# A change to a kernel

A Trainium2 kernel in Tile. Each change is traced through the code before it is run; then its result is given, and at the end why.

## The inputs

From the reference program:

~~~python
D_MODEL = 1024
BATCH = 1
SEQ = 256
DEPTH = 2
HEAD_DIM = 64
NSA_HEADS = 8
NSA_KV_HEADS = 2
NSA_GROUP = NSA_HEADS // NSA_KV_HEADS
RET_HEADS = 8
CMP_BLOCK = 32
CMP_STRIDE = 16
CMP_HIDDEN = 256
SEL_BLOCK = 64
N_SELECT = 16
N_LOCAL_SEL = 2
WINDOW = 512
Q_BLOCK = 128
RET_CHUNK = 128
D_FF = 3584
N_EXPERTS = 8
TOP_K = 2
PLE_DIM = 256
EPS = 1e-6
NEG_INF = -1e30
BIG = 1e9
N_DENSE = (DEPTH + 1) // 2
N_MOE = DEPTH // 2
NSA_Q_COLS = NSA_HEADS * HEAD_DIM
NSA_KV_COLS = NSA_KV_HEADS * HEAD_DIM
NSA_GATE_COLS = 3 * NSA_HEADS
RET_COLS = RET_HEADS * HEAD_DIM
SPLIT_SIZES = (NSA_Q_COLS,) + (NSA_KV_COLS,) * 6 + (NSA_GATE_COLS,) + (RET_COLS,) * 4
IN_COLS = NSA_Q_COLS + 6 * NSA_KV_COLS + NSA_GATE_COLS + 4 * RET_COLS
MIX_WIDTH = NSA_Q_COLS + RET_COLS
kernel_name = "hybrid_nsa_retention_moe_ple"
_drawn_inputs = setup_inputs
def setup_inputs(seed: int = 0) -> dict:
    key = jax.random.key(seed)
    k = jax.random.split(key, 21)
    nrm = lambda kk, shape, scale: jax.random.normal(kk, shape, jnp.float32) * scale
    gain = lambda kk, shape: 1.0 + 0.01 * jax.random.normal(kk, shape, jnp.float32)
    return {
        "x": nrm(k[0], (BATCH, SEQ, D_MODEL), 1.0),
        "p": nrm(k[1], (DEPTH, BATCH, SEQ, PLE_DIM), 1.0),
        "w_in": nrm(k[2], (DEPTH, D_MODEL, IN_COLS), D_MODEL ** -0.5),
        "w_out": nrm(k[3], (DEPTH, MIX_WIDTH, D_MODEL), MIX_WIDTH ** -0.5),
        "g_mix": gain(k[4], (DEPTH, D_MODEL)),
        "g_ffn": gain(k[5], (DEPTH, D_MODEL)),
        "g_ple": gain(k[6], (DEPTH, D_MODEL)),
        "g_final": gain(k[7], (D_MODEL,)),
        "cmp_pos": nrm(k[8], (DEPTH, 2, CMP_BLOCK, HEAD_DIM), 0.1),
        "cmp_w1": nrm(k[9], (DEPTH, 2, CMP_BLOCK, HEAD_DIM, CMP_HIDDEN), (CMP_BLOCK * HEAD_DIM) ** -0.5),
        "cmp_w2": nrm(k[10], (DEPTH, 2, CMP_HIDDEN, HEAD_DIM), CMP_HIDDEN ** -0.5),
        "ret_gn": gain(k[11], (DEPTH, RET_COLS)),
        "ffn_gate": nrm(k[12], (N_DENSE, D_MODEL, D_FF), D_MODEL ** -0.5),
        "ffn_up": nrm(k[13], (N_DENSE, D_MODEL, D_FF), D_MODEL ** -0.5),
        "ffn_down": nrm(k[14], (N_DENSE, D_FF, D_MODEL), D_FF ** -0.5),
        "moe_router": nrm(k[15], (N_MOE, D_MODEL, N_EXPERTS), D_MODEL ** -0.5),
        "moe_gate": nrm(k[16], (N_MOE, N_EXPERTS, D_MODEL, D_FF), D_MODEL ** -0.5),
        "moe_up": nrm(k[17], (N_MOE, N_EXPERTS, D_MODEL, D_FF), D_MODEL ** -0.5),
        "moe_down": nrm(k[18], (N_MOE, N_EXPERTS, D_FF, D_MODEL), D_FF ** -0.5),
        "ple_proj": nrm(k[19], (DEPTH, PLE_DIM, D_MODEL), PLE_DIM ** -0.5),
        "ple_gate": nrm(k[20], (DEPTH, D_MODEL, D_MODEL), D_MODEL ** -0.5),
    }
def setup_inputs(seed=0):
    import zlib
    import numpy as np
    out = dict(_drawn_inputs(seed))
    spreads = {}
    factors = {'g_ple': 200.0, 'g_final': 188.901, 'ret_gn': 10.033, 'g_ffn': 5.103, 'cmp_pos': 3.239}
    for name, (base, spread) in spreads.items():
        noise = np.random.default_rng([zlib.crc32(name.encode()), seed]).standard_normal(out[name].shape)
        drawn = base * np.exp(spread * noise) if base else spread * noise
        out[name] = __import__('jax').numpy.asarray(drawn.astype(out[name].dtype))
    for name, factor in factors.items():
        out[name] = (out[name] * factor).astype(out[name].dtype)
    return out
~~~

## The kernel

This version passes the check below. Parts that the changes do not touch are left out, as marked.

~~~python
from contextlib import ExitStack, nullcontext
import numpy as np
import concourse.bass as bass
import concourse.tile as tile
from concourse import mybir
from concourse._compat import with_exitstack
F32 = mybir.dt.float32
F32R = mybir.dt.float32r
I32 = mybir.dt.int32
AF = mybir.ActivationFunctionType
ALU = mybir.AluOpType
AX = mybir.AxisListType
S, D, FF, NE, PLE = 256, 1024, 3584, 8, 256
DEPTH = 2
# ... lines 15 to 23 stand in the diff
def slope(g, r):
    return 2.0 ** -(g * 4 + r + 1)
def shape_constants():
    c = {}
    c["ident"] = np.eye(128, dtype=np.float32)
    p = np.arange(128)[:, None]
    k = np.arange(256)[None, :]
    dist = (128 + p - k).astype(np.float64)
    c["dist"] = np.where(dist >= 0, dist, BIG).astype(np.float32)
    qs = np.empty((2, 64, 4), np.float32)
    sl = np.empty((128, 2, 4, 2), np.float32)
    for g in range(2):
        for r in range(4):
            qs[g, :, r] = -0.125 / slope(g, r)
            sl[:, :, r, g] = slope(g, r)
    c["qscale"] = qs.reshape(128, 4)
    c["slopes"] = sl.reshape(128, 16)
    dec = np.empty((128, 2, 4, 256), np.float32)
    n = np.arange(256)[None, :]
    for s in range(2):
        for ch in range(4):
            lg = np.log1p(-2.0 ** (-5.0 - (2 * ch + s)))
            dec[:, s, ch] = np.where(n >= p, np.exp(np.maximum(n - p, 0) * lg), 0.0) / 8.0
    c["decay"] = dec.reshape(128, 2048)
    t = np.arange(256).reshape(2, 128).T[:, :, None]
    n16 = np.arange(16)[None, None, :]
    dc = (t - (16 * n16 + 31)).astype(np.float64)
    ok = (dc >= 0) & (n16 < 15)
    c["cdist"] = np.where(ok, dc, BIG).astype(np.float32).reshape(128, 32)
    c["cmask"] = ok.astype(np.float32).reshape(128, 32)
    comb = np.zeros((4, 2, 16, 2, 16), np.float32)
    for g in range(2):
        for i in range(15):
            comb[:, g, i, g, i] = 1.0
    comb[:, 0, 15, :, :15] = 1.0
    c["comb"] = comb.reshape(128, 32)
    vm = np.zeros((4, 2, 16, 4, 2), np.float32)
    for a in range(4):
        for g in range(2):
            vm[a, g, :, a, g] = 1.0
# ... lines 64 to 73 stand in the diff
    for n in names:
        at[n] = (o, o + small[n].shape[1])
        o = at[n][1]
    return c, at
@with_exitstack
def trunk(ctx: ExitStack, tc: tile.TileContext, a, cst, at, out, stop=None):
    nc = tc.nc
    ctx.enter_context(nc.allow_non_contiguous_dma(reason="strided parameter loads")) if hasattr(
        nc, "allow_non_contiguous_dma") else None
    base = ctx.enter_context(tc.tile_pool(name="base", bufs=1))
    rawp = ctx.enter_context(tc.tile_pool(name="rawp", bufs=RAWS))
    hip = ctx.enter_context(tc.tile_pool(name="hip", bufs=PARTS))
    lop = ctx.enter_context(tc.tile_pool(name="lop", bufs=PARTS))
    nrm = ctx.enter_context(tc.tile_pool(name="nrm", bufs=1))
    small = ctx.enter_context(tc.tile_pool(name="small", bufs=2))
    psw = ctx.enter_context(tc.tile_pool(name="psw", bufs=4, space=bass.MemoryType.PSUM))
    psa = ctx.enter_context(tc.tile_pool(name="psa", bufs=4, space=bass.MemoryType.PSUM))
    def bank(n=512):
        w = psw.tile([128, 512], F32, name="w")
        return w
    def acc():
        w = psa.tile([128, 512], F32, name="acc")
        return w
    h = base.tile([128, NT, D], F32, name="h")
    pack = base.tile([128, cst["pack"].shape[1]], F32, name="pack")
    K = {n: pack[:, o0:o1] for n, (o0, o1) in at.items()}
    K["free"] = pack[:, at["qscale"][0]:at["qscale"][0] + 512]
    ident = K["ident"]
    gT = base.tile([128, 128], F32, name="gT")
    tri = base.tile([128, 2, 128], F32R, name="tri")
    one = small.tile([128, 128], F32, name="diag")
    nc.vector.memset(one, 1.0)
    nc.vector.tensor_copy(tri[:, 1], one)
    ones = tri[:, 1].bitcast(F32)
    rt = base.tile([128, KC, NE], F32, name="rt")
    def residual_in(N):
        for c in HALF:
            nc.sync.dma_start(h[:, 0, c], a["x"][0, 0:128, c])
            N.gains(c)
            if c.start == 0:
                nc.scalar.dma_start(ident, cst["pack"][:, 0:128])
# ... lines 115 to 126 left out
    def transpose_rows(rows):
        pg = bank()
        nc.tensor.transpose(pg[:, 0:128], rows, ident)
        nc.scalar.copy(gT, pg[:, 0:128])
        nc.scalar.copy(tri[:, 0], K["tri"])
    HALF = slice(0, 512), slice(512, 1024)
    marks = {}
# ... lines 134 to 141 left out
    def order(i, before):
        if before is not None:
# ... lines 144 to 147 left out
    def in_order():
        return tc.manual_schedule(engines={getattr(mybir.EngineType, n) for n in ("PE", "Activation", "DVE")})
    def split(raws, shape, behind=()):
        n = shape[0] * shape[1]
        hi = hip.tile([128, 2048], F32R, name="hi")
        lo = lop.tile([128, 2048], F32R, name="lo")
        o = 0
        for j, raw in enumerate(raws):
            c = slice(o, o + raw.shape[1])
            o += raw.shape[1]
            b = behind[j] if j < len(behind) else (None, None)
            order(nc.scalar.copy(hi[:, c], raw), b[0])
            order(nc.vector.tensor_tensor(lo[:, c], raw, hi[:, c].bitcast(F32), op=ALU.subtract), b[1])
        return tuple(x[:, :n].rearrange("p (a b) -> p a b", b=shape[1]) for x in (hi, lo))
# ... lines 162 to 165 left out
    def part(w, kk, cols=slice(None)):
        return pair(w, slice(None), kk, cols)
    def mm3(o, l, r, start, stop, skip=False, behind=None):
        order(nc.tensor.matmul(o, l[0], r[0], start=start, stop=False, skip_group_check=skip), behind)
        nc.tensor.matmul(o, l[0], r[1], start=False, stop=False, skip_group_check=skip)
        nc.tensor.matmul(o, l[1], r[0], start=False, stop=stop, skip_group_check=skip)
    def pair(x, *ix):
        return x[0].__getitem__(ix), x[1].__getitem__(ix)
    def rsqrt(v, n):
        x = small.tile([128, n], F32, name="rs_x", bufs=1)
        y = small.tile([128, n], F32, name="rs_y", bufs=1)
        w = small.tile([128, n], F32, name="rs_w", bufs=1)
        it = small.tile([128, n], I32, name="rs_i", bufs=1)
        nc.vector.tensor_scalar(x, v, EPS, None, op0=ALU.add)
        nc.vector.tensor_scalar(it, x.bitcast(I32), 1, None, op0=ALU.arith_shift_right)
        nc.vector.tensor_scalar(y.bitcast(I32), it, -1.0, float(0x5f3759df), op0=ALU.mult, op1=ALU.add)
        for _ in range(3):
            nc.vector.tensor_tensor(w, y, y, op=ALU.mult)
            nc.vector.scalar_tensor_tensor(w, w, -0.5, x, op0=ALU.mult, op1=ALU.mult)
            nc.vector.scalar_tensor_tensor(y, w, 1.5, y, op0=ALU.add, op1=ALU.mult)
        return y
    class Norm:
        def __init__(self, src, late=(True, True), last=False):
            self.last = last
# ... lines 190 to 193 left out
        def gains(self, c=slice(0, D)):
            n = c.stop - c.start
            nc.sync.dma_start(self.g[:, c], bass.AP(tensor=self.src.tensor, offset=self.src.offset + c.start,
                                                    ap=[[0, 128], [1, n]]))
            return self
        def part(self, t, c):
            if self.x is None:
                self.x = nrm.tile([128, NT, D], F32, name="xn")
            self.due[t].append(c)
            if self.last:
                return
            self.scale(t, c)
            if not self.late[t]:
                self.squares(t)
        def scale(self, t, c):
            marks["x"] = nc.vector.tensor_tensor(self.x[:, t, c], h[:, t, c], self.g[:, c], op=ALU.mult)
        def squares(self, t, behind=None):
            for c in self.due[t]:
                n = len(self.sums[t])
                self.sums[t].append(self.ss[:, t, n:n + 1])
                junk = nrm.tile([128, 512], F32, name="junk")[:, 0:c.stop - c.start]
                order(nc.scalar.activation(junk, h[:, t, c], AF.Square, scale=1.0 / 32.0, accum_out=self.sums[t][n]), behind)
            self.due[t] = []
        def begin(self):
            self.hi = nrm.tile([128, KC, S], F32R, name="xhi")
            self.lo = nrm.tile([128, KC, S], F32R, name="xlo")
            return self.hi, self.lo
        def tile(self, t):
            q = slice(t * 128, (t + 1) * 128)
            for b in range(KC // 4):
                p = bank()
                for j in range(4):
                    k = 4 * b + j
                    nc.tensor.transpose(p[:, j * 128:(j + 1) * 128], self.x[:, t, k * 128:(k + 1) * 128], ident)
                pv = p.rearrange("p (k s) -> p k s", k=4)
                ks = slice(4 * b, 4 * b + 4)
                hi = nc.scalar.copy(self.hi[:, ks, q], pv)
                lo = nc.vector.tensor_tensor(self.lo[:, ks, q], pv, self.hi[:, ks, q].bitcast(F32), op=ALU.subtract)
            return ((hi, lo),) * 2
# ... lines 233 to 251 left out
    def along(rs):
# ... lines 253 to 257 left out
        R = nrm.tile([128, S], F32, name="R")
        nc.vector.tensor_copy(R, p[:, 0:S])
        return R
    def to_pair(pool, src, shape, name, bufs=None):
        hi = pool.tile(shape, F32R, name=name + "h", bufs=bufs)
        lo = pool.tile(shape, F32R, name=name + "l", bufs=bufs)
        nc.scalar.copy(hi, src)
        nc.vector.tensor_tensor(lo, src, hi.bitcast(F32), op=ALU.subtract)
        return hi, lo
    def accumulate(src, nk, lhs, finish, early=(), ready=(), last=None, behind={}):
# ... lines 268 to 273 left out
        def one(t, c, p, u, kk, w):
# ... lines 275 to 311 left out
    def mixer(i, pool, N, after, between, then, first, heads):
# ... lines 313 to 347 left out
        R = along(rs)
# ... lines 349 to 383 left out
        brief = stack.enter_context(tc.tile_pool(name="nsap", bufs=1, reuse_waits="tile"))
# ... lines 385 to 387 left out
        for kv in range(2):
            pu = acc()
            wv = a["cmp_w1"][i, kv].rearrange("(j a) d n -> (a d) j n", a=2)
            for u in range(2):
                raw, v = load(wv[:, 8 * u:8 * u + 8, :], (8, 256))
                for jj in range(8):
                    j = 8 * u + jj
                    ct = j % 4
                    nc.tensor.matmul(pu[32 * ct:32 * ct + 32, 0:256], xsb[:, kv, j, :], v[:, jj, :],
                                     start=(j < 4), stop=(j >= 12), tile_position=(0, 32 * ct),
                                     skip_group_check=True)
# ... lines 399 to 402 left out
        pv = [acc(), acc()]
# ... lines 404 to 409 left out
                nc.tensor.matmul(pt[:, o:o + 32], us[kv][:, c * 128:(c + 1) * 128], K["comb"], start=True, stop=True)
# ... lines 411 to 421 left out
        pc = bank()
# ... lines 423 to 454 left out
        nc.vector.tensor_tensor(lcv, lcv, K["slopes"][:, :, None].to_broadcast([128, 16, 16]), op=ALU.mult)
        nc.vector.tensor_reduce(mc, lcv, axis=AX.X, op=ALU.min)
        nc.vector.tensor_tensor(lcv, lcv, mc[:, :, None].to_broadcast([128, 16, 16]), op=ALU.subtract)
        nc.scalar.activation(lcv, lcv, AF.Exp, scale=-1.0)
# ... lines 459 to 463 left out
        nc.vector.tensor_reduce(sc, lcv, axis=AX.X, op=ALU.add)
# ... lines 465 to 470 left out
        for t in range(NT):
# ... lines 472 to 474 left out
            for bi, br in enumerate((2, 1)):
                for g in range(2):
                    P = brief.tile([128, 4, nk], F32, name="P", bufs=3)
                    mn = small.tile([128, 4], F32, name="mn")
                    sm = small.tile([128, 4], F32, name="sm")
# ... lines 480 to 488 left out
                            nc.vector.tensor_tensor_reduce(P[:, c], plv[:, j], K["dist"][:, 256 - nk:256], slope(g, c),
                                                           3e38, ALU.add, ALU.min, mn[:, c:c + 1])
# ... lines 491 to 497 left out
                    for kc in range(t + 1):
# ... lines 499 to 506 left out
                        nc.tensor.matmul(po[g * 64:(g + 1) * 64, :], vsw[:, kc, br - 1, g * 64:(g + 1) * 64], pT,
                                         start=(bi == 0 and kc == 0), stop=False, tile_position=(0, 64 * g),
                                         skip_group_check=True)
# ... lines 510 to 598 left out
        for t in range(NT):
# ... lines 600 to 605 left out
            for c in range(4):
                nc.tensor.transpose(p[:, c * 128:(c + 1) * 128], cf[:, c * 128:(c + 1) * 128], ident)
            pw = p.rearrange("p (c q) -> p c q", c=4)
            q = slice(t * 128, (t + 1) * 128)
            for c in range(4):
                g = gT[:, 4 * i + c:4 * i + c + 1]
                nc.scalar.activation(mr_[0][:, c, q], pw[:, c], AF.Copy, scale=g)
                marks[f"mr{t}"] = nc.vector.scalar_tensor_tensor(mr_[1][:, c, q], pw[:, c], g, mr_[0][:, c, q].bitcast(F32),
                                                              op0=ALU.mult, op1=ALU.subtract)
        behind[3] = (None, normed), (None, marks["mr0"])
# ... lines 616 to 620 left out
    def dense(i, pool, keep, N, after, first):
# ... lines 622 to 627 left out
        def up(m):
            pb = {}
            for nm in "gu":
                pb[nm] = [bank(), bank()]
                for u in range(2):
# ... lines 633 to 636 left out
                    for c in range(4):
                        o = pb[nm][c // 2][:, (c % 2) * 256:(c % 2 + 1) * 256]
                        for kk in range(4):
                            mm3(o, part(w, kk, slice(c * 128, (c + 1) * 128)),
                                pair(x, slice(None), 4 * u + kk), start=(u == 0 and kk == 0 and c % 2 == 0),
# ... lines 642 to 645 left out
            for c2 in range(2):
                sg = pool.tile([128, 512], F32, name="fs", bufs=2)
                nc.vector.tensor_tensor(sg.rearrange("p (c s) -> p c s", c=2), pb["g"][c2].rearrange("p (c s) -> p c s", c=2),
                                        R[0][:, None, :].to_broadcast([128, 2, S]), op=ALU.mult)
                nc.scalar.activation(sg, sg, AF.Silu)
                pr = pool.tile([128, 512], F32, name="fp", bufs=2)
                nc.vector.tensor_tensor(pr, sg, pb["u"][c2], op=ALU.mult)
                hs.append(to_pair(pool, pr, [128, 512], "fh", bufs=4))
            return hs
        H, rs, R = {}, [], []
        def scales():
            rs.extend(N.factors(t)[0] for t in range(NT))
            R.append(along(rs))
        def lhs(k, t):
            o = (k % 2) * 256 + t * 128
            return pair(H[k // 4][(k // 2) % 2], slice(None), slice(o, o + 128))
        heads = []
        down = accumulate(lambda u: wd[:, 2 * u:2 * u + 2, :], 4 * FCH, lhs, residual(after(), rs),
                          last=lambda: heads.append(gate_of(i, 0)))
        for m in range(FCH):
            H[m] = up(m)
# ... lines 667 to 673 left out
    def ple_proj(i, pool, keep, name="pT", bufs=1, out="pp"):
        pin = nrm.tile([128, NT, PLE], F32, name="junk")
        nc.sync.dma_start(pin, a["p"][i, 0].rearrange("(t p) d -> p t d", p=128))
        pb = bank()
        for c in range(2):
            for t in range(NT):
                nc.tensor.transpose(pb[:, c * 256 + t * 128:c * 256 + (t + 1) * 128],
                                    pin[:, t, c * 128:(c + 1) * 128], ident)
        pT = to_pair(pool, pb, [128, 512], name, bufs)
        w = weights(a["ple_proj"][i].rearrange("(k p) n -> p k n", p=128), (2, 1024))
        pp = keep.tile([128, NT, D], F32, name=out)
        for t in range(NT):
            for n in range(2):
                o = bank()
                for kk in range(2):
                    mm3(o, pair(pT, slice(None), slice(kk * 256 + t * 128, kk * 256 + (t + 1) * 128)),
                        part(w, kk, slice(n * 512, (n + 1) * 512)), start=(kk == 0), stop=(kk == 1))
                nc.scalar.activation(pp[:, t, n * 512:(n + 1) * 512], o, AF.Copy, scale=0.5)
# ... lines 692 to 695 left out
    def ple(i, pool, N, pp, finish_h, after, ready, last, names):
        wg = a["ple_gate"][i].rearrange("(k p) n -> p k n", p=128)
        add = None
        if finish_h:
            ready = [gate_of(i, u) for u in range(2)]
            add = finish_h()
            add(0)
        x = N.begin()
        filled = N.tile(0)
        if add:
            add(1)
# ... lines 707 to 709 left out
        def finish(t, c, p):
            turns.append(turns.pop(0))
            g = pool.tile([128, 512], F32, name=turns[-1])[:, 0:c.stop - c.start]
            marks[f"gate{t}"] = nc.scalar.activation(g, p, AF.Tanh, scale=rs[t][1])
            nc.vector.scalar_tensor_tensor(g, g, 1.0, pp[:, t, c], op0=ALU.add, op1=ALU.mult)
            hs = h[:, t, c]
            nc.vector.tensor_tensor(hs, hs, g, op=ALU.add)
            nxt.part(t, c)
        for _ in accumulate(lambda u: wg[:, 2 * u:2 * u + 2, :], KC,
                            lambda k, t: pair(x, slice(None), k, slice(t * 128, (t + 1) * 128)), finish, early, ready, last,
                            {1: () if finish_h else filled}):
            pass
    def moe(i, pool, N, after, aside):
# ... lines 723 to 726 left out
        gates = pool.tile([128, NT, NE], F32, name="gate")
        pos = pool.tile([128, NT, NE], F32, name="pos")
        ovi = pool.tile([128, 1], I32, name="ovi")
        pl = [acc()[:, 0:NE] for t in range(NT)]
        sel = pool.tile([128, NT, NE], F32R, name="sel")
        lg = pool.tile([128, NT, NE], F32, name="lg")
        tie = K["tie"].rearrange("p (e f) -> p e f", f=NE)
        for t in range(NT):
            xt = []
            for b in range(KC // 4):
                p = bank()
                for j in range(4):
                    k = 4 * b + j
                    nc.tensor.transpose(p[:, j * 128:(j + 1) * 128], N.x[:, t, k * 128:(k + 1) * 128], ident)
                xt.append(pool.tile([128, 4, 128], F32, name=("H0", "H1", "H2", "sm")[2 * t + b]))
                marks["xt"] = nc.scalar.copy(xt[b].rearrange("p j s -> p (j s)"), p)
            for k in range(KC):
                nc.tensor.matmul(pl[t], xt[k // 4][:, k % 4], rt[:, k, :], start=(k == 0), stop=(k == KC - 1))
            rs.append(N.factors(t)[0])
        cmp = pool.tile([128, NT, 3, NE, NE], F32, name="H0")
        for t in range(NT):
            marks["lg"] = nc.vector.tensor_scalar(lg[:, t], pl[t], rs[t], None, op0=ALU.mult)
            c1, c2, rk = cmp[:, t, 0], cmp[:, t, 1], cmp[:, t, 2, 0]
            mine = lg[:, t, :, None].to_broadcast([128, NE, NE])
            other = lg[:, t, None, :].to_broadcast([128, NE, NE])
            nc.vector.tensor_tensor(c1, other, mine, op=ALU.is_gt)
            nc.vector.tensor_tensor(c2, other, mine, op=ALU.is_equal)
            nc.vector.tensor_tensor(c2, c2, tie, op=ALU.mult)
            nc.vector.tensor_tensor(c1, c1, c2, op=ALU.add)
            nc.vector.tensor_reduce(rk, c1, axis=AX.X, op=ALU.add)
            marks["sel"] = nc.vector.tensor_scalar(sel[:, t], rk, 1.5, None, op0=ALU.is_lt)
            pp = bank()[:, 0:NE]
            nc.tensor.matmul(pp, tri[:, 0], sel[:, t], start=True, stop=(t == 0))
            if t:
                nc.tensor.matmul(pp, tri[:, 1], sel[:, 0], start=False, stop=True)
            nc.vector.scalar_tensor_tensor(pos[:, t], pp, 1.0, sel[:, t].bitcast(F32), op0=ALU.add, op1=ALU.mult)
            nc.vector.tensor_scalar(pos[:, t], pos[:, t], -1.0, None, op0=ALU.add)
# ... lines 764 to 770 stand in the diff
            nc.vector.tensor_reduce(mx, lg, axis=AX.X, op=ALU.max)
            nc.vector.tensor_tensor(gate, lg, mx[:, :, None].to_broadcast([128, NT, NE]), op=ALU.subtract)
            nc.scalar.activation(gate, gate, AF.Exp)
            nc.vector.tensor_tensor(gate, gate, sel.bitcast(F32), op=ALU.mult)
            nc.vector.tensor_reduce(mx, gate, axis=AX.X, op=ALU.add)
            nc.vector.reciprocal(mx, mx)
            nc.vector.tensor_tensor(gate, gate, mx[:, :, None].to_broadcast([128, NT, NE]), op=ALU.mult)
        wg, wu, wd = (a[n] for n in ("moe_gate", "moe_up", "moe_down"))
        xp = pool
        def select(g):
# ... lines 781 to 790 stand in the diff
            G[2] = gs = xp.tile([128, 3, 2], F32, name="gs", bufs=2)
            gr = xp.tile([128, NT, GRP + 1], F32, name="gr", bufs=2)
            for t in range(NT):
                nc.vector.tensor_copy(gr[:, t, 0:GRP], gates[:, t, GRP * g:GRP * g + GRP])
                nc.vector.tensor_copy(gr[:, t, GRP:], rs[t])
            p = bank()
            pv = p[:, 0:3 * (GRP + 1)].rearrange("p (b c) -> p b c", b=3)
            for b in range(3):
# ... lines 799 to 806 stand in the diff
            sm, gs = G[1:3]
            G[3] = sT = xp.tile([128, 3, S], F32, name="sT")
            for b in range(3):
                p = bank()
                for t in range(NT):
                    nc.tensor.transpose(p[:, t * 128:(t + 1) * 128], sm[:, t, b].bitcast(F32), ident)
                nc.scalar.activation(sT[:, b], p[:, 0:S], AF.Copy, scale=gs[:, b, 1:2])
        def gather(G, k):
            sm, xg = G[1], G[4]
            p = bank()
            for c in [slice(0, 384)] if k + 1 < KC else [slice(128 * b, 128 * b + 128) for b in range(3)]:
                for j, (src, t) in enumerate((src, t) for src in (xhi, xlo) for t in range(NT)):
                    nc.tensor.matmul(p[:, c], src[:, t, k * 128:(k + 1) * 128],
                                     sm[:, t].rearrange("p b s -> p (b s)")[:, c], start=(j == 0), stop=(j == 2 * NT - 1))
            nc.scalar.copy(xg[:, k].rearrange("p b s -> p (b s)"), p[:, 0:384])
        count, held = [0], {}
        def stretch(src):
            raw = held.pop(count[0], None)
            if raw is None:
                raw, _ = load(src, (GRP, 512))
            if count[0] == RAWS - 1:
                for j, x in enumerate(spare):
                    nc.sync.dma_start(x, ahead_of[RAWS + j].rearrange("p e n -> p (e n)"))
# ... lines 830 to 840 stand in the diff
            xg = G[4]
            for k in range(KC):
# ... lines 843 to 873 stand in the diff
            nc.vector.tensor_tensor(hs, p, hs, op=ALU.add)
        def spill(base):
            one = xp.tile([128, NT, 128], F32R, name="sm")
            st = nrm.tile([128, S], F32R, name="R")
            gs = xp.tile([128, 3, 2], F32, name="gs", bufs=2)
            xg = nrm.tile([128, 2, KC, 128], F32R, name="xn")
            raw = nrm.tile([128, 512], F32, name="junk")
            wt = xp.tile([128, 5, 512], F32R, name="xg")
            sg = xp.tile([128, 512], F32, name="H0")
            fh = wt[:, 3], wt[:, 4]
            pd = [acc(), acc()]
            w, y = (wt[:, 0], wt[:, 1]), (wt[:, 2, 0:256], wt[:, 2, 256:512])
            gr = xp.tile([128, NT, 2], F32, name="gr", bufs=2)
            def fetch(src):
                nc.sync.dma_start(raw, src)
                nc.scalar.copy(w[0], raw)
                nc.vector.tensor_tensor(w[1], raw, w[0].bitcast(F32), op=ALU.subtract)
# ... lines 891 to 897 stand in the diff
                p = bank()
                for t in range(NT):
                    nc.tensor.transpose(p[:, t * 128:(t + 1) * 128], one[:, t].bitcast(F32), ident)
                nc.scalar.copy(st, p[:, 0:S])
                p = bank()
                for t in range(NT):
                    nc.tensor.matmul(p[:, 0:2], one[:, t].bitcast(F32), gr[:, t], start=(t == 0), stop=(t == NT - 1))
                nc.vector.tensor_copy(gs[:, 0, 0:2], p[:, 0:2])
                nc.vector.tensor_tensor(gs[:, 1, 0:1], gs[:, 0, 0:1], gs[:, 0, 1:2], op=ALU.mult)
                for v, src in enumerate((xhi, xlo)):
                    for k in range(KC):
                        p = bank()
                        for t in range(NT):
                            nc.tensor.matmul(p[:, 0:128], src[:, t, k * 128:(k + 1) * 128], one[:, t],
                                             start=(t == 0), stop=(t == NT - 1))
                        nc.scalar.copy(xg[:, v, k], p[:, 0:128])
                for m in range(FCH):
                    po = []
                    for src in (wg, wu):
                        po.append(bank())
                        for k in range(KC):
                            fetch(src[g, m, k, :, j, :])
                            mm3(po[-1], (xg[:, 0, k], xg[:, 1, k]), w, start=(k == 0), stop=(k == KC - 1))
                    nc.scalar.activation(sg, po[0], AF.Silu, scale=gs[:, 0, 1:2])
                    nc.vector.tensor_tensor(sg, sg, po[1], op=ALU.mult)
                    p = bank()
                    for c in range(4):
                        nc.tensor.transpose(p[:, c * 128:(c + 1) * 128], sg[:, c * 128:(c + 1) * 128], ident)
                    nc.scalar.copy(fh[0], p)
                    nc.vector.tensor_tensor(fh[1], p, fh[0].bitcast(F32), op=ALU.subtract)
                    for c in range(4):
                        for n in range(2):
                            fetch(wd[g, m, n, c, :, j, :])
                            mm3(pd[n], pair(fh, slice(None), slice(c * 128, (c + 1) * 128)), w,
                                start=(m == 0 and c == 0), stop=(m == FCH - 1 and c == 3))
                for b in range(4):
                    q = pd[b // 2][:, (b % 2) * 256:(b % 2 + 1) * 256]
                    nc.scalar.activation(y[0], q, AF.Copy, scale=gs[:, 1, 0:1])
                    nc.vector.scalar_tensor_tensor(y[1], q, gs[:, 1, 0:1], y[0].bitcast(F32), op0=ALU.mult,
                                                   op1=ALU.subtract)
                    for t in range(NT):
                        hs = h[:, t, b * 256:(b + 1) * 256]
                        p = bank()[:, 0:256]
                        nc.tensor.matmul(p, st[:, t * 128:(t + 1) * 128], y[0], start=True, stop=False)
                        nc.tensor.matmul(p, st[:, t * 128:(t + 1) * 128], y[1], start=False, stop=True)
                        nc.vector.tensor_tensor(hs, p, hs, op=ALU.add)
        G = select(0)
        for t in range(NT):
            nc.scalar.copy(xhi[:, t], N.x[:, t])
            order(nc.vector.tensor_tensor(xlo[:, t], N.x[:, t], xhi[:, t].bitcast(F32), op=ALU.subtract),
                  marks["selm"] if t else None)
        Y = xp.tile([128, 3, D], F32, name="Y")
# ... lines 950 to 957 stand in the diff
                if m == 0 and g:
                    G = select(g)
                    for k in range(KC):
                        gather(G, k)
                og = column(wg, G, m, acc, (lambda k: gather(G, k)) if first else None)
# ... lines 963 to 998 stand in the diff
            N2.part(t, HALF[0])
        down(G, m, hT, Y, 1, acc)
        def finish():
            po = [scatter(G, Y, t, 1, bank()) for t in range(NT)]
            def add(t):
                settle(t, 1, po[t])
                N2.part(t, HALF[1])
            return add
        return finish
    def finish():
        for t in range(NT):
            nc.sync.dma_start(out[0, t * 128:(t + 1) * 128, :], h[:, t])
    def row(name, i):
        return a[name][i:i + 1, :]
    box = {"mix": Norm(row("g_mix", 0), (False, False))}
    residual_in(box["mix"])
    rows = []
    def later(key, src, late=(True, True), last=False):
        def make():
            box[key] = Norm(src, late, last).gains()
            return box[key]
        return make
    heads = []
    for i in range(DEPTH):
        with tc.tile_pool(name="mixp", bufs=1, reuse_waits="tile") as pool:
            N, first = box["mix"], []
            mixer(i, pool, N, later("ffn", row("g_ffn", i), (i % 2 == 0,) * 2),
                  (lambda: rows.append(rest_in(N))) if i == 0 else lambda: None,
                  (lambda: transpose_rows(rows[0])) if i == 0 else lambda: None,
                  (lambda: first.append(gate_weights(i, 0, 0, ((None, marks["mr1"]),)))) if i % 2 == 0 else None,
# ... lines 1029 to 1032 left out
        with ExitStack() as ctx1:
            def open_pool(name):
                return ctx1.enter_context(tc.tile_pool(name=name, bufs=1, reuse_waits="tile"))
            if i % 2 == 0:
                keep = open_pool("keep")
                with tc.tile_pool(name="ffnp", bufs=1, reuse_waits="tile") as pool:
                    pp, ready = dense(i, pool, keep, box["ffn"], later("ple", row("g_ple", i)), first)
            else:
                pool = open_pool("moep")
                kept = []
                add = moe(i, pool, box["ffn"], later("ple", row("g_ple", i)), lambda xp: kept.append(ple_proj(i, xp, pool, "st", out="pp")))
# ... lines 1044 to 1046 left out
            end = i + 1 == DEPTH
            with in_order() if i % 2 else nullcontext():
                ple(i, pool if i % 2 else open_pool("plep"), box["ple"], pp, add if i % 2 else None,
                    later("mix", a["g_final"] if end else row("g_mix", i + 1), (end, True), end), ready,
                    None if end else lambda: heads.append(value_weights(i + 1)),
# ... lines 1052 to 1055 left out
    for t in range(NT):
        parts = list(N.due[t])
        N.squares(t, marks[f"gate{t}"])
        for c in parts:
            N.scale(t, c)
    for t in range(NT):
        r = N.factors(t)[0]
        for n, c in enumerate(HALF):
# ... lines 1064 to 1066 left out
            else:
                nc.scalar.activation(y, y, AF.Copy, scale=r)
            nc.sync.dma_start(out[0, t * 128:(t + 1) * 128, c], y)
def arrays_of(inputs):
    a = {n: np.ascontiguousarray(v) for n, v in inputs.items()}
    o = np.cumsum((0, 512) + (128,) * 6 + (24,) + (512,) * 4)
    q, kc, vc, ks, vs, kw, vw, gl, qr, kr, vr, gr = (a["w_in"][:, :, o[j]:o[j + 1]] for j in range(12))
    q = q.reshape(DEPTH, D, 2, 4, 64).transpose(0, 1, 3, 2, 4).reshape(DEPTH, D, 512)
    a["w_in"] = np.concatenate((vr, kw, ks, kc, vc, q, vs, vw, gl, qr, kr, gr), axis=2)
    w = a["w_out"].copy()
    w[:, :512] = a["w_out"][:, :512].reshape(DEPTH, 2, 4, 64, D).transpose(0, 2, 1, 3, 4).reshape(DEPTH, 512, D)
    a["w_out"] = w
    for n in ("moe_gate", "moe_up"):
        v = a[n].reshape(-1, NE // GRP, GRP, KC, 128, FCH, 512)
        a[n] = np.ascontiguousarray(v.transpose(0, 1, 5, 3, 4, 2, 6)[0])
    v = a["moe_down"].reshape(-1, NE // GRP, GRP, FCH, 4, 128, 2, 512)
    a["moe_down"] = np.ascontiguousarray(v.transpose(0, 1, 3, 6, 4, 5, 2, 7)[0])
    return a
def build(nc, a, stop=None):
    feed = {}
    def dram(name, v):
        feed[name] = v
        return nc.dram_tensor(name, v.shape, mybir.dt.from_np(v.dtype), kind="ExternalInput").ap()
    args = {n: dram("in_" + n, v) for n, v in a.items()}
    cs, at = shape_constants()
    cst = {n: dram("cst_" + n, v) for n, v in cs.items()}
    out = nc.dram_tensor("out_y", (1, S, D), F32, kind="ExternalOutput").ap()
    with tile.TileContext(nc) as tc:
        trunk(tc, args, cst, at, out, stop=stop)
# ... lines 1096 to 1103 left out
~~~

## The check

Each version is built for the chip and then run in the instruction-level simulator with its race detector on. The run must end, and the outputs must be finite and agree with the reference within bounds. A version can fail by a data race, a semaphore race, a deadlock, NaN or inf, wrong values, a read of memory that it has not written, or a refusal by the build. The simulator fills memory that was never written with NaN and refuses most reads of bytes that still belong to an earlier tile. Tile gives a tile its slot at its first write; tiles of one tag take their slots in the order in which the code first writes them, while other ready work may be reordered; a deadlock over slots is found when the kernel is built.

## Change 1, to the kernel above

~~~diff
--- before.py
+++ after.py
@@ -15,9 +15,9 @@
 KC = D // 128
 NT = S // 128
 FCH = FF // 512
-CAP = 96
-GRP, UNIT = 4, 32
-NB = CAP // UNIT
+GRP, UNIT, MORE = 4, 32, 2
+NB = 3
+FIX = 64
 BIG = 1e30
 EPS = 1e-6
 RAWS, PARTS = 8, 3
@@ -64,10 +64,12 @@
     c["vmask"] = vm.reshape(128, 8)
     c["tri"] = (np.arange(128)[:, None] < np.arange(128)[None, :]).astype(np.float32)
     c["slots"] = np.broadcast_to(np.arange(128, dtype=np.float32)[None], (128, 128)).copy()
-    c["whose"] = np.tile(np.kron(np.eye(GRP), np.ones((UNIT, 1))), (1, NB)).astype(np.float32)
+    c["whose"] = np.tile(np.kron(np.eye(GRP), np.ones((UNIT, 1))), (1, 2)).astype(np.float32)
+    c["unit"] = (np.arange(128) // UNIT % MORE).astype(np.float32)[:, None]
+    c["full"] = np.broadcast_to(FIX + UNIT * np.arange(GRP, dtype=np.float32)[None], (128, GRP)).copy()
     e = np.arange(8)
     c["tie"] = np.broadcast_to((e[None, :] < e[:, None]).astype(np.float32).reshape(1, 64), (128, 64)).copy()
-    names = ("ident", "qscale", "slopes", "cdist", "cmask", "comb", "vmask", "dist", "tri", "tie", "whose", "slots")
+    names = ("ident", "qscale", "slopes", "cdist", "cmask", "comb", "vmask", "dist", "tri", "tie", "whose", "unit", "full", "slots")
     small = {n: c.pop(n) for n in names}
     c["pack"] = np.concatenate([small[n] for n in names], axis=1)
     at, o = {}, 0
@@ -764,7 +766,40 @@
         pc = bank()[:, 0:NE]
         for t in range(NT):
             nc.tensor.matmul(pc, tri[:, 1], sel[:, t], start=(t == 0), stop=(t == NT - 1))
-        nc.vector.tensor_reduce(ovi, pc, axis=AX.X, op=ALU.max)
+        q = pool.tile([128, 6, NE], F32, name="units")
+        need, end, ahead, cap, left, off = (q[:, j] for j in range(6))
+        count_of, spos = (pool.tile([128] + n + [NE], F32, name=z) for n, z in (([], "count"), ([NT], "spos")))
+        nc.vector.tensor_copy(count_of, pc)
+        over = pool.tile([128, NE, GRP], F32, name="over")
+        nc.vector.tensor_tensor(over, pc[:, :, None].to_broadcast([128, NE, GRP]),
+                                K["full"][:, None, :].to_broadcast([128, NE, GRP]), op=ALU.is_gt)
+        nc.vector.tensor_reduce(need, over, axis=AX.X, op=ALU.add)
+        endv, needv = (x.rearrange("p (g e) -> p g e", g=NE // GRP) for x in (end, need))
+        nc.vector.tensor_copy(endv[:, :, 0], needv[:, :, 0])
+        for e in range(1, GRP):
+            nc.vector.tensor_tensor(endv[:, :, e], endv[:, :, e - 1], needv[:, :, e], op=ALU.add)
+        nc.vector.tensor_tensor(ahead, end, need, op=ALU.subtract)
+        dpos = pool.tile([128, NT, NE], F32, name="dpos")
+        nc.vector.tensor_scalar(off, ahead, float(UNIT), float(1 - FIX), op0=ALU.mult, op1=ALU.add)
+        nc.vector.tensor_tensor(dpos, pos, off[:, None, :].to_broadcast([128, NT, NE]), op=ALU.add)
+        nc.vector.scalar_tensor_tensor(dpos, pos, float(FIX), dpos, op0=ALU.is_ge, op1=ALU.mult)
+        nc.vector.tensor_scalar(dpos, dpos, -1.0, None, op0=ALU.add)
+        who = pool.tile([128, NE // GRP, MORE, GRP - 1], F32, name="who")
+        eid = pool.tile([128, NE // GRP, MORE], I32, name="eid")
+        nc.vector.tensor_tensor(who, endv[:, :, None, 0:GRP - 1].to_broadcast([128, NE // GRP, MORE, GRP - 1]),
+                                K["slots"][:, None, 0:MORE, None].to_broadcast([128, NE // GRP, MORE, GRP - 1]),
+                                op=ALU.is_le)
+        nc.vector.tensor_tensor(who[:, :, :, 0], who[:, :, :, 0], who[:, :, :, 1], op=ALU.add)
+        nc.vector.tensor_tensor(eid, who[:, :, :, 0], who[:, :, :, 2], op=ALU.add)
+        def beyond():
+            nc.vector.tensor_scalar(cap, ahead, -float(UNIT), float(FIX + MORE * UNIT), op0=ALU.mult, op1=ALU.add)
+            nc.vector.tensor_scalar(cap, cap, float(FIX), None, op0=ALU.max)
+            nc.vector.tensor_tensor(left, count_of, cap, op=ALU.subtract)
+            most = pool.tile([128, 1], F32, name="most")
+            nc.vector.tensor_reduce(most, left, axis=AX.X, op=ALU.max)
+            nc.vector.tensor_scalar(ovi, most, 0.0, None, op0=ALU.max)
+            for t in range(NT):
+                nc.vector.tensor_tensor(spos[:, t], pos[:, t], cap, op=ALU.subtract)
         def weigh():
             gate = gates
             mx = pool.tile([128, NT], F32, name="mx")
@@ -781,10 +816,17 @@
             sm = xp.tile([128, NT, 3, 128], F32R, name="sm")
             for t in range(NT):
                 for e in range(GRP):
-                    at_e = pos[:, t, GRP * g + e:GRP * g + e + 1]
-                    marks["selm"] = nc.vector.tensor_scalar(
-                        sm[:, t, :, UNIT * e:UNIT * e + UNIT], K["slots"][:, 0:CAP].rearrange("p (b s) -> p b s", b=NB),
-                        at_e, None, op0=ALU.is_equal)
+                    ge = slice(GRP * g + e, GRP * g + e + 1)
+                    nc.vector.tensor_scalar(
+                        sm[:, t, 0:2, UNIT * e:UNIT * e + UNIT], K["slots"][:, 0:FIX].rearrange("p (b s) -> p b s", b=2),
+                        pos[:, t, ge], None, op0=ALU.is_equal)
+                d = sm[:, t, 2].rearrange("p (w s) -> p w s", w=2)
+                twice = K["slots"][:, None, 0:MORE * UNIT].to_broadcast([128, 2, MORE * UNIT])
+                nc.vector.tensor_scalar(d, twice, dpos[:, t, GRP * g:GRP * g + 1], None, op0=ALU.is_equal)
+                for e in range(1, GRP):
+                    ge = slice(GRP * g + e, GRP * g + e + 1)
+                    marks["selm"] = nc.vector.scalar_tensor_tensor(d, twice, dpos[:, t, ge], d.bitcast(F32),
+                                                                   op0=ALU.is_equal, op1=ALU.add)
             return [g, sm, None, None, xp.tile([128, KC, 3, 128], F32, name="xg")]
         def factors(G):
             g, sm = G[:2]
@@ -799,8 +841,14 @@
                 for t in range(NT):
                     nc.tensor.matmul(pv[:, b], sm[:, t, b].bitcast(F32), gr[:, t], start=(t == 0), stop=(t == NT - 1))
             own = xp.tile([128, 3, GRP], F32, name="own", bufs=2)
+            mask = xp.tile([128, 2, GRP], F32, name="mask", bufs=2)
             nc.vector.tensor_copy(gs[:, :, 0], pv[:, :, GRP])
-            nc.vector.tensor_tensor(own, pv[:, :, 0:GRP], K["whose"].rearrange("p (b e) -> p b e", b=3), op=ALU.mult)
+            nc.vector.tensor_scalar(mask[:, 0], ahead[:, GRP * g:GRP * g + GRP], K["unit"], None, op0=ALU.is_le)
+            nc.vector.tensor_scalar(mask[:, 1], end[:, GRP * g:GRP * g + GRP], K["unit"], None, op0=ALU.is_gt)
+            nc.vector.tensor_tensor(mask[:, 0], mask[:, 0], mask[:, 1], op=ALU.mult)
+            nc.vector.tensor_tensor(own[:, 0:2], pv[:, 0:2, 0:GRP], K["whose"].rearrange("p (b e) -> p b e", b=2),
+                                    op=ALU.mult)
+            nc.vector.tensor_tensor(own[:, 2], pv[:, 2, 0:GRP], mask[:, 0], op=ALU.mult)
             nc.vector.tensor_reduce(gs[:, :, 1], own, axis=AX.X, op=ALU.add)
             nc.vector.tensor_tensor(gs[:, :, 1], gs[:, :, 1], gs[:, :, 0], op=ALU.mult)
         def back(G):
@@ -830,11 +878,20 @@
                     held[RAWS + j] = x
             count[0] += 1
             return raw.rearrange("p (a b) -> p a b", a=GRP)
-        def quad(P, x, w, start, stop):
+        WIDE = 512, 512, 256
+        def unit_weights(g, w):
+            hi = hip.tile([128, 2048], F32R, name="hi").bitcast(F32)[:, 0:512]
+            lo = lop.tile([128, 2048], F32R, name="lo").bitcast(F32)[:, 0:512]
+            nc.scalar.copy(hi, w[:, bass.ds(units[g][0], 1), :].rearrange("p e n -> p (e n)"))
+            nc.vector.tensor_copy(lo, w[:, bass.ds(units[g][1], 1), :].rearrange("p e n -> p (e n)"))
+            return hi, lo
+        def quad(g, P, x, w, start, stop):
+            wu2 = unit_weights(g, w)
             for b in range(3):
                 for e in range(GRP):
                     o = UNIT * e
-                    nc.tensor.matmul(P[b][o:o + UNIT, :], x[:, b, o:o + UNIT], w[:, e, :], start=start, stop=stop,
+                    v = w[:, e, :] if b < 2 else wu2[e % MORE][:, e // MORE * 256:e // MORE * 256 + 256]
+                    nc.tensor.matmul(P[b][o:o + UNIT, 0:WIDE[b]], x[:, b, o:o + UNIT], v, start=start, stop=stop,
                                      tile_position=(0, o), skip_group_check=True)
         def column(src, G, m, new, ahead=None):
             P = [new() for b in range(3)]
@@ -843,31 +900,41 @@
                 w = stretch(src[G[0], m, k])
                 if ahead is not None and k + 1 < KC:
                     ahead(k + 1)
-                quad(P, xg[:, k], w, k == 0, k == KC - 1)
+                quad(G[0], P, xg[:, k], w, k == 0, k == KC - 1)
             return P
         def turn(H):
             hT = xp.tile([128, 4, 3, 128], F32, name="hT", bufs=2)
             for b in range(3):
                 p = acc()
-                for c in range(4):
+                for c in range(WIDE[b] // 128):
                     nc.tensor.transpose(p[:, c * 128:(c + 1) * 128], H[b][:, c * 128:(c + 1) * 128], ident)
-                nc.scalar.copy(hT[:, :, b], p.rearrange("p (c s) -> p c s", c=4))
+                if b < 2:
+                    nc.scalar.copy(hT[:, :, b], p.rearrange("p (c s) -> p c s", c=4))
+                    continue
+                for half in range(2):
+                    v = p[:, 0:256].rearrange("p (c s) -> p c s", c=2)[:, :, None, half * 64:half * 64 + 64]
+                    nc.scalar.copy(hT[:, 2 * half:2 * half + 2, b].rearrange("p c (w s) -> p c w s", w=2),
+                                   v.to_broadcast([128, 2, 2, 64]))
             return hT
         def down(G, m, hT, Y, n, new):
             P = [new() for b in range(3)]
             for c in range(4):
                 w = stretch(wd[G[0], m, n, c])
-                quad(P, hT[:, c], w, c == 0, c == 3)
+                quad(G[0], P, hT[:, c], w, c == 0, c == 3)
             for b in range(3):
-                y = Y[:, b, n * 512:(n + 1) * 512]
+                y = Y[:, b, n * WIDE[b]:(n + 1) * WIDE[b]]
                 if m:
-                    nc.vector.tensor_tensor(y, P[b], y, op=ALU.add)
+                    nc.vector.tensor_tensor(y, P[b][:, 0:WIDE[b]], y, op=ALU.add)
                 else:
-                    nc.scalar.copy(y, P[b])
+                    nc.scalar.copy(y, P[b][:, 0:WIDE[b]])
         def scatter(G, Y, t, n, p):
-            for b in range(3):
+            for b in range(2):
                 nc.tensor.matmul(p, G[3][:, b, t * 128:(t + 1) * 128], Y[:, b, n * 512:(n + 1) * 512], start=(b == 0),
-                                 stop=(b == 2))
+                                 stop=False, skip_group_check=True)
+            for half in range(2):
+                r = slice(64 * half, 64 * half + 64)
+                nc.tensor.matmul(p[:, half * 256:half * 256 + 256], G[3][r, 2, t * 128:(t + 1) * 128],
+                                 Y[r, 2, n * 256:(n + 1) * 256], start=False, stop=True, skip_group_check=True)
             return p
         def settle(t, n, p):
             hs = h[:, t, n * 512:(n + 1) * 512]
@@ -891,7 +958,7 @@
             for e in range(NE):
                 g, j = e // GRP, e % GRP
                 for t in range(NT):
-                    nc.vector.tensor_scalar(one[:, t], K["slots"], float(base), pos[:, t, e:e + 1],
+                    nc.vector.tensor_scalar(one[:, t], K["slots"], float(base), spos[:, t, e:e + 1],
                                             op0=ALU.add, op1=ALU.is_equal)
                     nc.vector.tensor_copy(gr[:, t, 0:1], gates[:, t, e:e + 1])
                     nc.vector.tensor_copy(gr[:, t, 1:2], rs[t])
@@ -950,8 +1017,12 @@
         pp = xp.tile([128, 2048], F32, name="pp")
         spare = [pp, Y.rearrange("p b n -> p (b n)")[:, 0:2048], nrm.tile([128, 2048], F32, name="xn")]
         ahead_of = {j: (wg, wu)[j // KC][0, 0, j % KC] for j in range(RAWS, 2 * KC)}
+        units = []
+        for g in range(NE // GRP):
+            units.append([nc.values_load(eid[0:1, g, u:u + 1], engines=[en], min_val=0, max_val=GRP - 1)
+                          for u, en in enumerate((mybir.EngineType.Activation, mybir.EngineType.DVE))])
         gather(G, 0)
-        prev = left = None
+        prev = last = None
         for g in range(NE // GRP):
             for m in range(FCH):
                 first, final = g + m == 0, g + 1 == NE // GRP and m + 1 == FCH
@@ -963,36 +1034,38 @@
                 if m == 0:
                     if first:
                         weigh()
+                        beyond()
                     factors(G)
                 if prev is not None:
                     hT = turn(prev[2])
-                if left is not None:
+                if last is not None:
                     for t in range(NT):
                         for n in range(2):
-                            settle(t, n, scatter(left, Y, t, n, bank()))
-                    left = None
+                            settle(t, n, scatter(last, Y, t, n, bank()))
+                    last = None
                 ou = column(wu, G, m, bank)
                 H = [xp.tile([128, 512], F32, name=f"H{b}") for b in range(3)]
                 for b in range(3):
-                    nc.scalar.activation(H[b], og[b], AF.Silu, scale=G[2][:, b, 0:1])
-                    nc.vector.tensor_tensor(H[b], H[b], ou[b], op=ALU.mult)
+                    v = H[b][:, 0:WIDE[b]]
+                    nc.scalar.activation(v, og[b][:, 0:WIDE[b]], AF.Silu, scale=G[2][:, b, 0:1])
+                    nc.vector.tensor_tensor(v, v, ou[b][:, 0:WIDE[b]], op=ALU.mult)
                 if m == 1:
                     back(G)
                 if prev is not None:
                     for n, new in enumerate((acc, bank)):
                         down(prev[0], prev[1], hT, Y, n, new)
                     if prev[1] == FCH - 1:
-                        left = prev[0]
+                        last = prev[0]
                 prev = (G, m, H)
                 if final:
                     N2 = after()
                     aside(xp)
         flag = nc.values_load(ovi[0:1, 0:1], min_val=0, max_val=S)
         hT = turn(H)
-        with tc.If(flag > CAP):
-            spill(CAP)
-        with tc.If(flag > CAP + 128):
-            spill(CAP + 128)
+        with tc.If(flag > 0):
+            spill(0)
+        with tc.If(flag > 128):
+            spill(128)
         down(G, m, hT, Y, 0, acc)
         for t in range(NT):
             settle(t, 0, scatter(G, Y, t, 0, bank()))
~~~

### Trace

1. Hunks in order.
- Constants: CAP goes; GRP=4, UNIT=32, MORE=2, NB=3, FIX=64.
- shape_constants: `whose` becomes [128,8]; new `unit` [128,1] and `full` [128,4] = 64, 96, 128, 160; pack order changes.
- Routing: new moep tiles units, count, spos, over, dpos, who, eid (I32), most; `beyond()` now writes cap, left, most, ovi, spos.
- select: sm blocks 0-1 come from pos, block 2 from dpos.
- factors: new `mask` tile; `own` written in two pieces.
- unit_weights/quad: hi/lo tiles from hip/lop, register slices of w; block 2 is 256 wide.
- turn, down, scatter: block 2 narrowed; scatter adds two K=64 matmuls into p.
- spill: uses spos; bases 0 and 128.
- Main loop: values_load of eid; `left` renamed `last`; H narrowed.

2. Constants. `whose` is kron [128,4] tiled twice = 8 columns, matching `rearrange(b=2)`. `unit` on partition p is (p//32)%2: 0,1,0,1 by quadrant. K slices come from `at`, so the offsets follow the new order. `ident` stays first, matching `cst["pack"][:, 0:128]`.

3. Routing with counts 70, 60, 100, 50 in one group. `over` = count > (64,96,128,160) gives need = 1,0,2,0; end = 1,1,3,3; ahead = 0,1,1,3.
- Expert 0, pos 64..69: off = -63, dpos = 1..6, minus 1 = 0..5, unit 0.
- Expert 2, pos 64..99: off = 32-63 = -31, dpos = 33..68, minus 1 = 32..67. Slots 32..63 match; 64..67 match nothing.
- cap = max(128-32·ahead, 64) = 128, 96, 96, 64. Expert 2 spills pos 96..99 with spos 0..3, exactly the unmatched four.
- Expert 3 with ahead=3: dpos ≥ 96 for pos ≥ 64, unmatched, and cap 64 sends those to spill.
- pos = -1 or pos < 64 gives dpos = -1, no match; spos is negative there.
Can two experts share a dynamic slot? Expert e spans 32·ahead to below 32·end, so the ranges are disjoint and the added one-hots stay 0/1.

4. eid. who[u,e] = end[e] ≤ u for e in 0..2. u=0: 0,0,0 → expert 0. u=1: 1,1,0 → expert 2. The maximum is 3, equal to `max_val=GRP - 1`. The adds read fp32 and the last one writes I32 into SBUF, with small exact values. `pc` in PSUM is the single PSUM input of `over`.

5. Name clash. `ahead` in moe is the tile; `column`'s parameter `ahead` shadows it only inside `column`. The lambda there calls `gather`, which does not use it. `left` is now the tile slice, and the loop variable is `last`. `beyond()` runs at first, before `values_load(ovi)` and before spill reads spos.

6. select and factors. d = sm[:,t,2] viewed as [128,2,64] gets the same one-hot twice, so slot columns s and s+64 match. The first `tensor_scalar` writes all 128 columns before the adds read them. mask[p,e] = (ahead ≤ unit) and (end > unit). Partitions 0-31 and 64-95 are unit 0, and 32-63 and 96-127 are unit 1, agreeing with the duplicated columns. `K["unit"]` and both inputs start at partition 0. `own[:,0:2]` and `own[:,2]` cover all three rows before the reduce.

7. quad for gate and up, b=2. e=0: rows 0-31, hi[:,0:256]. e=1: rows 32-63, lo[:,0:256]. e=2: rows 64-95, hi[:,256:512]. e=3: rows 96-127, lo[:,256:512]. So rows 0-63 hold FF columns 0-255 and rows 64-127 hold columns 256-511. Each matmul has its own column tile and quadrant, so `start` clears only that quadrant's bits. `units[g][0]` is loaded on Activation and used by `nc.scalar.copy`; `units[g][1]` is on DVE and used by `nc.vector.tensor_copy`. Both tiles are written on 0:512 before PE reads them. Each pair is read only inside its own quad, so 3 slots rotate with no cycle in the printed lines.

8. turn, b=2. Two transposes fill p[:,0:256]; only H[2][:,0:256] is read, which step 7's rows and the narrowed Silu write. half=0 takes transposed columns 0-63 (FF chunks 0,1) into hT c=0,1, duplicated. half=1 takes columns 64-127 (chunks 2,3) into c=2,3. All of hT[:,:,2] is written. ScalarE may read PSUM.

9. down, b=2. Rows 0-63 get output columns 0-255 of half n, and rows 64-127 get columns 256-511, summed over c=0..3. They land in Y[:,2,n·256:(n+1)·256], which is written at m=0 and added to afterwards. Y[:,2,512:1024] is never read now. `spare[1]` covers flat 0:2048, blocks 0 and 1 only.

10. scatter, values. b=0 has start=True over the whole bank p; b=1 accumulates. half=0 adds `G[3][0:64,2,...]`ᵀ·`Y[0:64,2,...]` into p[:,0:256]. half=1 adds the partitions 64-127 product into p[:,256:512]. The bits are set by b=0, so both add. The arithmetic agrees with step 9.

11. scatter, ordering. Do these matmuls collide in p?
- p is one `bank()` tile, [128,512] fp32 = 2 KiB, one bank.
- half=0 has both operands on partitions 0-63; half=1 has both on 64-127. The Trainium skill (TensorE: Matmul & The Clock Gate) states that the row tile follows the operands' start partition, and that matmuls on distinct row groups run concurrently, starting a few ns apart. It orders their starts and ends but does not keep them from overlapping.
- So half=0 is row tile 0 and half=1 is row tile 64. Each has M=128, so each writes all four quadrants of the bank, 256 fp32 columns wide.
- The Trainium skill (PSUM — Partial Sum Buffer) states that different row tiles may not access one bank at the same time and that software must synchronise them. Two such writes into one bank × quadrant raise the collision error at 4 or more columns, and disjoint columns of a bank still collide.
- What separates them? They are issued back to back in the `half` loop with no `order(...)` and no other instruction between. Tile gives two TensorE instructions on one tile queue order only, which does not suffice across row tiles. `skip_group_check=True` adds no wait.
- The earlier tiled matmuls in quad differ only in column tile and write disjoint quadrants, so this is the first cross-row-tile pair in the printed lines.
The first scatter runs at g=1, m=1, after group 0's last down sets `last`. There t=0, n=0 issues the unordered pair into one bank, and every later scatter repeats it.

12. spill. `flag` is max(count - cap, 0), at most 192, under `max_val=S`. spill(0) covers spos 0..127 and spill(128) covers 128..255. Block-0/1 and dynamic tokens have negative spos, so none is counted twice.

13. Space. The new moep tiles total about 0.7 KiB per partition after padding. The full sum cannot be formed because lines are left out.

14. Weighing. Index arithmetic, masks, written-before-read coverage and the spill split all close in steps 3-10 and 12. The open fault is step 11: two row-tile matmuls write one PSUM bank with nothing beyond queue order, on every scatter and for any input. A build refusal over space or the register slices stays possible but is not shown by any printed line. The forecast is a PSUM bank conflict reported as a data race at the first scatter.

Verdict before the run: it fails with a data race (chance of passing: 27 in 100).

### Result

The version failed with a data race.

~~~text
PsumBankConflict: PSUM bank conflict (core 0): PE WRITE(w_10004) and the earlier PE WRITE(w_10004) both use PSUM bank 2, partitions 0-31, and nothing orders them: the earlier instruction is PE instruction #6083 and engine PE is only synchronized with PE instructions through #6044. PSUM collision: two Tensor Engine matmuls from different row tiles (stationary operands at SBUF partitions 0 and 64, tiling mode 64x128) write the same PSUM bank quadrant (partitions 0-127 and 0-127) without ordering. The PE array runs different row tiles of one tiling mode concurrently; on trn2 this is NRT error 1004 (PSUM_COLLISION) at 4 or more fp32 columns per matmul and silently wrong sums at 1-2 columns.
Prior Instruction I-10007 :  PE Matmult out=[dt.float32@w_10004_set:[[512, 128], [1, 256]]] in=[dt.float32@Y_5952_set+2048:[[3072, 64], [1, 256]], dt.float32@sT_6711_set+512:[[768, 64], [1, 128]]] start_tensor_calc=False stop_tensor_calc=True tile_size=(64, 128) tile_position=(0, 0) 
Current Instruction I-10008 :  PE Matmult out=[dt.float32@w_10004_set+256:[[512, 128], [1, 256]]] in=[dt.float32@Y_5952_set+198656:[[3072, 64], [1, 256]], dt.float32@sT_6711_set+49664:[[768, 64], [1, 128]]] start_tensor_calc=False stop_tensor_calc=True tile_size=(64, 128) tile_position=(64, 0)  update:S[PE_49]+=3
~~~

## Trying a fix

Step 11 found this: I-10007 and I-10008 are the two `half` matmuls of `scatter`, row tiles 0 and 64, both writing w_10004 in PSUM bank 2. Repair: one 128-row matmul for block 2, with each half's `Y` rows zero in the other's columns; `Y` already has room.

~~~diff
--- before.py
+++ after.py
@@ -922,18 +922,16 @@
                 w = stretch(wd[G[0], m, n, c])
                 quad(G[0], P, hT[:, c], w, c == 0, c == 3)
+            for b, r0, rows in ((0, 0, 128), (1, 0, 128), (2, 0, 64), (2, 64, 64)):
+                o = n * 512 + 4 * r0
+                y = Y[r0:r0 + rows, b, o:o + WIDE[b]]
+                v = P[b][r0:r0 + rows, 0:WIDE[b]]
+                if m:
+                    nc.vector.tensor_tensor(y, v, y, op=ALU.add)
+                else:
+                    nc.scalar.copy(y, v)
+        def scatter(G, Y, t, n, p):
             for b in range(3):
-                y = Y[:, b, n * WIDE[b]:(n + 1) * WIDE[b]]
-                if m:
-                    nc.vector.tensor_tensor(y, P[b][:, 0:WIDE[b]], y, op=ALU.add)
-                else:
-                    nc.scalar.copy(y, P[b][:, 0:WIDE[b]])
-        def scatter(G, Y, t, n, p):
-            for b in range(2):
                 nc.tensor.matmul(p, G[3][:, b, t * 128:(t + 1) * 128], Y[:, b, n * 512:(n + 1) * 512], start=(b == 0),
-                                 stop=False, skip_group_check=True)
-            for half in range(2):
-                r = slice(64 * half, 64 * half + 64)
-                nc.tensor.matmul(p[:, half * 256:half * 256 + 256], G[3][r, 2, t * 128:(t + 1) * 128],
-                                 Y[r, 2, n * 256:(n + 1) * 256], start=False, stop=True, skip_group_check=True)
+                                 stop=(b == 2))
             return p
         def settle(t, n, p):
@@ -1015,4 +1013,5 @@
                   marks["selm"] if t else None)
         Y = xp.tile([128, 3, D], F32, name="Y")
+        nc.vector.memset(Y[:, 2], 0.0)
         pp = xp.tile([128, 2048], F32, name="pp")
         spare = [pp, Y.rearrange("p b n -> p (b n)")[:, 0:2048], nrm.tile([128, 2048], F32, name="xn")]
~~~

All three matmuls of `scatter` now contract over 128 partitions, so no pair of row tiles remains. Rows 0-63 fill columns 0-255 of each half of block 2 and rows 64-127 fill columns 256-511; the memset zeros stay elsewhere, because `spare[1]` ends before block 2. No tile grows. The risks are the earlier first write of `Y` and a later fault, in `spill` or in the values, that the stopped run hid. Chance of passing: 77 in 100.

The patched version passed the check.

The run confirms the cure: no race shows and the values agree, though the patched version was not run on a chip. The forecast's risks, the earlier first write of `Y` and a hidden later fault, did not show in this check. The patch gives up the two 64-row products of `scatter` for one 128-row, 512-column product, half of it with zeros. Narrow gate, up and down work stays, and no order was added.

## Why change 1 failed

The rule that decides comes from the Trainium skill (PSUM — Partial Sum Buffer): different row tiles may not write one bank at the same time, and software must order them. The kernel before the change contracted over all 128 partitions in `scatter`, so it had no such pair.

A chip would be harmed too: the same page reports error 1004 at 4 or more columns (not run on a chip).

The trace in hindsight. The forecast before the first run was right, and step 11 decided it. That the failing pair is the scatter at g=1, m=1 is likely, since the message names no group.

The build doubts of steps 13 and 14 are settled: the build accepted the space and the register slices. The code of steps 3 to 8 stands unchanged in the patched version, which passes in the simulator. Step 9's layout of `Y` block 2 was changed by the repair: its columns 512 to 1023 are now read. Step 7's slot rotation and step 11's "first cross-row-tile pair" spoke only of the printed lines, and step 13 left the full space sum open.

To carry over. When a change slices matmul operands to start at different partitions, such as 0 and 64, check whether matmuls from those row tiles, with only queue order between them, write the same PSUM bank and quadrant. When they are of one tiling mode, disjoint columns and queue order do not separate them.
